# A change to a kernel

A Trainium2 kernel in Tile. Each change is traced through the code before it is run; then its result is given, and at the end why.

## The inputs

From the reference program:

~~~python
D_MODEL = 1024
BATCH = 1
SEQ = 2048
DEPTH = 1
CHUNK = 64
NORM_EPS = 1e-6
ATT_HEADS = 8
ATT_HEAD_DIM = 64
ATT_WIDTH = ATT_HEADS * ATT_HEAD_DIM
LEFT_CHUNKS = 8
BAND_CHUNKS = LEFT_CHUNKS + 1
MAX_REL_DIST = 256
N_REL = 2 * MAX_REL_DIST + 1
MLSTM_HEADS = 4
MLSTM_HEAD_DIM = 128
MLSTM_WIDTH = MLSTM_HEADS * MLSTM_HEAD_DIM
CONV_WIDTH = 4
D_FF = 4 * D_MODEL
IN_SIZES = (ATT_WIDTH, ATT_WIDTH, ATT_WIDTH,
            MLSTM_WIDTH, MLSTM_WIDTH, MLSTM_WIDTH, MLSTM_WIDTH,
            MLSTM_HEADS, MLSTM_HEADS,
            D_MODEL, D_MODEL)
D_IN = 3 * ATT_WIDTH + 4 * MLSTM_WIDTH + 2 * MLSTM_HEADS + 2 * D_MODEL
kernel_name = "hybrid_gated_chunkattn_mlstm_block"
_drawn_inputs = setup_inputs
def setup_inputs(seed: int = 0) -> dict:
    key = jax.random.key(seed)
    ks = jax.random.split(key, 16)
    f32 = jnp.float32
    nrm = lambda k, shape, scale: jax.random.normal(k, shape, f32) * scale
    return {
        "x": nrm(ks[0], (BATCH, SEQ, D_MODEL), 1.0),
        "mix_norm_g": 1.0 + nrm(ks[1], (DEPTH, D_MODEL), 0.02),
        "w_in": nrm(ks[2], (DEPTH, D_MODEL, D_IN), D_MODEL ** -0.5),
        "conv_w": nrm(ks[3], (DEPTH, CONV_WIDTH, 2 * MLSTM_WIDTH), CONV_WIDTH ** -0.5),
        "conv_b": nrm(ks[4], (DEPTH, 2 * MLSTM_WIDTH), 0.01),
        "b_igate": nrm(ks[5], (DEPTH, MLSTM_HEADS), 0.1),
        "b_fgate": 3.0 + 3.0 * jax.random.uniform(ks[6], (DEPTH, MLSTM_HEADS), f32),
        "rel_bias": nrm(ks[7], (DEPTH, ATT_HEADS, N_REL), 0.2),
        "mh_norm_g": 1.0 + nrm(ks[8], (DEPTH, MLSTM_WIDTH), 0.02),
        "w_att_proj": nrm(ks[9], (DEPTH, ATT_WIDTH, D_MODEL), ATT_WIDTH ** -0.5),
        "w_mlstm_proj": nrm(ks[10], (DEPTH, MLSTM_WIDTH, D_MODEL), MLSTM_WIDTH ** -0.5),
        "w_out": nrm(ks[11], (DEPTH, D_MODEL, D_MODEL), D_MODEL ** -0.5),
        "ffn_norm_g": 1.0 + nrm(ks[12], (DEPTH, D_MODEL), 0.02),
        "w_up": nrm(ks[13], (DEPTH, D_MODEL, D_FF), D_MODEL ** -0.5),
        "w_down": nrm(ks[14], (DEPTH, D_FF, D_MODEL), D_FF ** -0.5),
        "final_norm_g": 1.0 + nrm(ks[15], (D_MODEL,), 0.02),
    }
def setup_inputs(seed=0):
    import zlib
    import numpy as np
    out = dict(_drawn_inputs(seed))
    spreads = {}
    factors = {'mix_norm_g': 4.739,
     'conv_b': 64.0,
     'b_igate': 200.0,
     'rel_bias': 6.763,
     'mh_norm_g': 78.421,
     'ffn_norm_g': 11.096,
     'final_norm_g': 22.894}
    for name, (base, spread) in spreads.items():
        noise = np.random.default_rng([zlib.crc32(name.encode()), seed]).standard_normal(out[name].shape)
        drawn = base * np.exp(spread * noise) if base else spread * noise
        out[name] = __import__('jax').numpy.asarray(drawn.astype(out[name].dtype))
    for name, factor in factors.items():
        out[name] = (out[name] * factor).astype(out[name].dtype)
    return out
~~~

## The kernel

This version passes the check below. Parts that the changes do not touch are left out, as marked.

~~~python
import collections
import concourse.bass as bass
import concourse.tile as tile
# ... lines 4 to 10 stand in the diff
D = 1024
S = 2048
T = 512
NB = S // T
NT = T // P
KT = D // P
AH, AD = 8, 64
MH = 4
FF = 4096
EPS = 1e-6
MID = (EPS * 1024 / 128) ** 0.5
NEG = -1e30
# ... lines 23 to 45 left out
class Event:
    def __init__(self):
        self.at = None
class Pool:
    def __init__(self, items):
        self.free = [((0.0, "sp"), n, i) for n, i in enumerate(items)]
        self.n = len(items)
# ... lines 53 to 64 left out
class Flow:
# ... lines 66 to 68 left out
    LAT = dict(pe=dict(act=190.0, dve=190.0, pool=190.0),
               act=dict(pe=220.0, act=130.0, dve=130.0, pool=180.0),
               dve=dict(pe=220.0, act=130.0, dve=130.0, pool=155.0), pool=dict(pe=290.0, act=130.0, dve=60.0),
               sp=dict())
# ... lines 73 to 78 left out
    def spawn(self, gen, prio=2):
        th = Thread(gen, prio, self.count, self.now)
        self.count += 1
        self._step(th, None)
    def set(self, ev):
        ev.at = self.now
    def put(self, pool, *items, late=0.0):
        for i in items:
            pool.free.append(((self.now[0] + late, self.now[1]), pool.n, i))
            pool.n += 1
            if isinstance(pool, Banks):
                pool.dense.discard(id(i))
# ... lines 91 to 176 left out
def act_ns(n, ps=False, ap=0):
    return (51 if ps else 93) + 0.834 * n + 93 * ap
def dve_ns(n):
    return 70 + 1.042 * n
# ... lines 181 to 184 left out
class Layer:
    LATE = 4000.0
    def __init__(self, tc, pool, psum, io):
        self.tc, self.nc, self.io = tc, tc.nc, io
        self.fl = Flow()
        self.make_tiles(pool, psum)
    def make_tiles(self, pool, psum):
# ... lines 192 to 194 left out
        self.wsplit = Pool([f32r(f"wsp{i}", 2, 1024) for i in range(3)])
        self.wraw = Pool([f32(f"wraw{i}", 1024) for i in range(4)])
# ... lines 197 to 212 stand in the diff
        self.ghead = f32("ghead", MH)
# ... lines 214 to 221 stand in the diff
                   ("lf", "a", "e", "d", "s", "s2", "p", "bc", "bl", "u", "um", "ml", "mt")}
        self.gf = [f32(f"g_gf{i}", NT, 8) for i in range(NB - 1)]
        self.rq = f32("r_q", 2, NT)
        self.rows = [None, None]
        self.rin = [f32(f"r_in{b}", NT) for b in range(NB)]
        self.ex = f32("g_ex", 4, 16)
        self.rec_room, self.sum_room = Pool([0] * N_REC), Pool([0])
        self.hs = Pool([f32(f"hs{i}", 8, NT) for i in range(2)])
        self.rr = {n: f32(f"r_{n}", NT) for n in ("z0", "z1")}
    def setup(self):
        nc, io = self.nc, self.io
        nc.vector.memset(self.half, -0.5)
        nc.vector.memset(self.ones, 1.0)
        (bk,) = yield "get", self.banks, 1
        yield "pe", 0
        for _ in range(10):
# ... lines 238 to 245 left out
        yield "sp", 700, 2000
        nc.sync.dma_start(self.const, io["consts"].rearrange("p (a b) -> p a b", a=2))
        self.fl.set(self.ev_const)
    def setup_late(self):
# ... lines 250 to 278 stand in the diff
        for h in range(MH):
            nc.vector.memset(self.cst[h], 0.0)
        for i in range(2):
            nc.vector.memset(self.cum[i], -3e38)
    def weights(self):
        part = lambda q, m: ("part", (q, m))
# ... lines 285 to 287 left out
        yield from (part(Q_IN[IN_FIRST[0]], m) for m in range(7))
# ... lines 289 to 307 left out
    def loader(self):
        fl, io = self.fl, self.io
# ... lines 310 to 337 left out
    def sum_w(self, q, after=()):
        fl, V = self.fl, self.nc.vector
        yield "get", self.sum_room, 1
        for h in range(2):
# ... lines 342 to 345 left out
            kept = [Event() for _ in range(4)]
# ... lines 347 to 349 left out
            for n, dst, x, y in ((0, a, c, a), (2, c, d, c), (1, a, d, a), (3, b, b, a)):
                if n == 1:
                    yield "wait", [kept[0]]
# ... lines 353 to 355 left out
            yield "wait", kept
# ... lines 357 to 363 left out
    def split_w(self, i, src, raw, sent=None):
# ... lines 365 to 373 left out
        self.fl.put(self.wraw, raw, late=self.LATE)
    def split_first(self, src, raw, sent):
        fl, nc = self.fl, self.nc
# ... lines 377 to 379 left out
        for k, ev in enumerate(evs):
# ... lines 381 to 399 left out
        fl, nc = self.fl, self.nc
# ... lines 401 to 408 left out
        fl, V = self.fl, self.nc.vector
# ... lines 410 to 437 left out
        fl.put(self.wraw, d, late=self.LATE)
        yield "wait", [spilt[1]]
        yield from sub(3, a, c, a)
        fl.put(self.wraw, c, late=self.LATE)
        yield from self.split_now(i + 5, b)
        yield "wait", [spilt[2]]
        fl.put(self.wraw, b, late=self.LATE)
        yield from self.split_now(i + 6, a)
        yield "wait", [spilt[3]]
        fl.put(self.wraw, a, late=self.LATE)
# ... lines 448 to 452 left out
    def mm3(self, ps, lh, ll, rh, rl, first, last):
        mm = self.nc.tensor.matmul
        mm(ps, lh, rh, start=first, stop=False)
        mm(ps, lh, rl, start=False, stop=False)
        mm(ps, ll, rh, start=False, stop=last)
    def token_tiles(self, srcs, evs, after, release=False):
        fl = self.fl
# ... lines 460 to 482 left out
        fl = self.fl
# ... lines 484 to 495 left out
    def quad(self, A, aev, after, release):
        fl = self.fl
        bank, clear = {}, {}
        mm = self.nc.tensor.matmul
        for m, z in enumerate(PLACES):
            w = yield from self.next_w()
            wv = w.rearrange("p a (k n c) -> p a k n c", k=4, n=2)
            for n in range(2):
# ... lines 504 to 506 left out
                else:
                    yield "wait", [clear[z, n]]
                ps = bank[z, n]
                for k in range(4):
                    if aev[m][k] is not None:
                        yield "wait", [aev[m][k]]
# ... lines 513 to 521 left out
    def product(self, p, m, A, aev, bank, clear, release):
        fl = self.fl
        mm = self.nc.tensor.matmul
        new = clear is None
        for kk in range(1 if p is None else 2):
# ... lines 527 to 529 left out
            for n in range(2):
                if new and kk == 0:
                    bank += (yield "dense", self.banks, 1)
                elif kk == 0:
                    yield "wait", [clear[n]]
                ps = bank[n]
                for k in range(4 if p is None else 2):
                    g = 2 * kk + k
                    yield "wait", [aev[m][g]]
# ... lines 539 to 545 left out
                    else:
                        a = a[:, :, (2 * p + n) * P:(2 * p + n + 1) * P]
                        for x, y in ((0, 0), (1, 0), (0, 1)):
                            mm(ps, a[:, y], wv[:, x, k], start=start and x == y == 0,
                               stop=stop and y == 1, skip_group_check=True)
            fl.put(self.wsplit, w)
        if release is not None:
            fl.put(release, *A[m])
    def in_far(self, A, aev, ring):
# ... lines 555 to 561 stand in the diff
                got = [[[None, None] for _ in range(2)] for _ in IN_ORDER]
                gev = [[E2() for _ in range(2)] for _ in IN_ORDER]
                room = Pool([0] * (4 + 2 * g))
# ... lines 565 to 570 left out
            for i, name in enumerate(IN_ORDER):
# ... lines 572 to 589 left out
                bank, clear = [], E2()
                yield from self.product(p, batch[0], A, aev, bank, None, release)
                if g == 0:
                    t, tev, other = [None, None], E2(), []
                    for n in range(2):
                        fl.spawn(self.park_first(n, t, tev[n], bank[n], clear[n], o), 1)
                    yield from self.product(p, batch[1], A, aev, other, None, release)
                    for n in range(2):
                        fl.spawn(self.park_u2(i, n, t, tev[n], other[n], kept[i][0][n], o), 1)
                    yield from self.product(p, batch[2], A, aev, bank, clear, release)
# ... lines 600 to 612 stand in the diff
                             self.finish_far(finish, n, "a22", 1, got[i], gev[i], bank[n], clear[n], o, room), 1)
                yield from self.product(p, batch[1], A, aev, bank, clear, release)
# ... lines 615 to 625 stand in the diff
        (t[n],) = yield "get", self.ctx, 1
        yield "act!", act_ns(512, True)
        self.nc.scalar.copy(t[n][:, o:o + 512], ps)
        self.fl.set(clear)
# ... lines 630 to 644 left out
    def unpark(self, g, kept, got, gev, room):
        for i, name in enumerate(IN_ORDER):
            o = off(name)
            for x in range(g)[::-1]:
                for n in range(2):
                    yield "get", room, 1
                    yield "wait", [kept[i][x][n]]
# ... lines 652 to 674 left out
        fl = self.fl
# ... lines 676 to 681 left out
    def reserve(self, room, n, after=None):
        if after is not None:
            yield "wait", [after]
        for _ in range(n):
            self.fl.put(room, *(yield "get", self.rpool, 1))
    def down(self, s, m, ring, A, aev, blocks, room):
        fl = self.fl
        mm = self.nc.tensor.matmul
        bank = {}
        for c in range(4):
# ... lines 692 to 698 left out
            for q in range(2):
                w = yield from self.next_w()
                wv = w.rearrange("p a (k n c) -> p a k n c", k=4, n=2)
                for n in range(2):
# ... lines 703 to 705 left out
                    for k in range(4):
                        yield "wait", [aev[m, c][k]]
# ... lines 708 to 715 left out
    def dense(self):
        fl = self.fl
        self.banks.want = 4
# ... lines 719 to 728 left out
        self.banks.want = 0
# ... lines 730 to 750 left out
        for s in range(NS):
# ... lines 752 to 757 left out
            for i in range(N_F):
# ... lines 759 to 763 left out
                if i == N_F - 2:
                    D = {}, {(m, c): [Event() for _ in range(4)] for m in ORDER for c in range(4)}
# ... lines 766 to 789 left out
        fl = self.fl
# ... lines 791 to 795 left out
    def project(self, b, room):
        fl, B = self.fl, self.blk[b]
        none = [None] * KT
        gates = {}
# ... lines 800 to 802 left out
        for j in range(4):
            att = {}
            fl.set(go[j + 1])
            for x in range(2):
                bks = yield from self.pair_tile(B["mix"][4 * x:4 * x + 4], none, "get")
# ... lines 808 to 815 left out
        fl = self.fl
# ... lines 817 to 829 left out
    def merge(self, b, x, j, bk, gates, att):
        fl, V = self.fl, self.nc.vector
        yield "wait", [gates[x, j][1]]
# ... lines 833 to 847 left out
    def norm_in(self, b):
        fl, nc = self.fl, self.nc
        B = self.blk[b]
        r, ev = self.rin[b], [Event() for _ in range(KT)]
        (slot,) = yield "get", self.sc, 1
        tot = slot[0]
# ... lines 854 to 860 left out
        yield "wait", ev
        (bk,) = yield "get", self.banks, 1
        yield "pe~", 900
        for t in range(NT):
            nc.tensor.matmul(bk[:, 2 * t:2 * t + 2], tot[:, t * P:(t + 1) * P], self.ones,
                             start=True, stop=True)
        fl.put(self.sc, slot)
        yield "dve", 75
# ... lines 869 to 875 stand in the diff
        fl, nc = self.fl, self.nc
        for b in (2, 3):
            r, q = self.rin[b], self.rq
            for t in range(NT):
                for g in range(2):
# ... lines 881 to 884 left out
                    nc.sync.dma_start(x5, self.io["x"][row:row + P, g * T:g * T + T])
                    yield "act", act_ns(T, ap=1)
                    nc.scalar.activation(x5, x5, AF.Square, accum_out=q[:, g, t:t + 1])
                    fl.put(self.temp, x)
            yield "dve", 75
# ... lines 890 to 896 stand in the diff
        fl, nc = self.fl, self.nc
# ... lines 898 to 913 left out
    def square_in(self, b, k, x, tot, ev):
        fl, nc = self.fl, self.nc
# ... lines 916 to 932 left out
        if k > 0:
            yield "wait", [ev[k - 1]]
# ... lines 935 to 938 left out
    def split(self, src, dst, scale=1.0):
# ... lines 940 to 951 left out
        fl, B = self.fl, self.blk[b]
# ... lines 953 to 975 left out
    def head(self, b, h, vs, k, q):
        fl, nc, B = self.fl, self.nc, self.blk[b]
        j, rows = h // 2, slice(h % 2 * 64, h % 2 * 64 + 64)
# ... lines 979 to 1012 left out
        fl, nc = self.fl, self.nc
# ... lines 1014 to 1027 left out
    def unit(self, b, h, u, k, q, bias, done):
        fl, nc, B = self.fl, self.nc, self.blk[b]
# ... lines 1030 to 1039 left out
        for kt in range(min(first.values()), i0 + 6):
            use = [i for i in prob if first[i] <= kt <= i + 4]
# ... lines 1042 to 1059 left out
    def weigh(self, b, h, u, pieces, slots, pev, done):
        fl, nc, B = self.fl, self.nc, self.blk[b]
        i0 = 2 * u
        yield "wait", [B["vp_ev"][h // 2]]
        yield "wait", [pev[0]]
        (bk,) = yield "get", self.banks, 1
# ... lines 1066 to 1068 left out
        for pc, sl, ev in zip(pieces, slots, pev):
            yield "wait", [ev]
# ... lines 1071 to 1083 left out
        (tmp,) = yield "get", self.temp, 1
# ... lines 1085 to 1107 left out
        fl, B = self.fl, self.blk[b]
# ... lines 1109 to 1113 left out
        fl, B = self.fl, self.blk[b]
# ... lines 1115 to 1125 left out
        B = self.blk[b]
# ... lines 1127 to 1129 left out
        B = self.blk[b]
        B["mix"] = yield "get", room, 8
        self.fl.set(B["mix_got"])
    def scores(self, b, i, k, q, bias, sct, ev):
        fl, nc = self.fl, self.nc
# ... lines 1135 to 1140 left out
        bks = yield "get", self.banks, halves
# ... lines 1142 to 1165 left out
    def turn(self, piece, slot, prob, first, ev):
        fl, nc = self.fl, self.nc
        (bk,) = yield "get", self.banks, 1
# ... lines 1169 to 1171 left out
        for kt, use in piece:
            for i in use:
                c = (kt - first[i]) * P
                nc.tensor.transpose(bk[:, o:o + P], prob[i][0][:, c:c + P], self.ident)
                o += P
        yield "act", act_ns(o, True)
        nc.scalar.copy(slot[:, 0, :o], bk[:, :o])
        yield "dve", dve_ns(o)
# ... lines 1180 to 1186 stand in the diff
            yield "wait", [self.blk[0]["gates"]]
        (tmp,) = yield "get", self.temp, 1
        if more:
            (add,) = yield "get", self.temp, 1
            yield "wait", [self.gate_ev]
            yield "sp", 800, 2000
# ... lines 1193 to 1202 stand in the diff
            fl.put(self.temp, add)
        yield "pe~", 436
        for c in range(NT):
            nc.tensor.transpose(bk[:, c * 40:c * 40 + 40], tmp[:40, c * P:(c + 1) * P], self.ident[:40, :40])
        gf = self.gf[b % 3]
        gv = bk[:, :160].rearrange("p (a b) -> p a b", a=NT)
        for n in (0, 32):
            yield "dve", 100
            V.tensor_add(gf, gv[:, :, n:n + 8], gf if n else self.bif)
# ... lines 1212 to 1222 stand in the diff
            for k in range(4):
                yield "pe", 433
                for j in range(2):
                    self.nc.tensor.matmul(bk[:40], self.gw[:, k0 + k], A[m][k][:, j],
                                          start=start and x == k == j == 0,
# ... lines 1228 to 1241 stand in the diff
        v4 = lambda n: sm[n].rearrange("p (a b) -> p a b", a=NT)
        gf = self.gf[b % 3]
        ig, fg = gf[:, :, 0:4], gf[:, :, 4:8]
        yield "dve", 85
        V.scalar_tensor_tensor(v4("a"), fg, -1.0, fg, op0=ALU.mult, op1=ALU.max)
# ... lines 1247 to 1250 left out
        V.tensor_scalar(d, e, 2.0, None, op0=ALU.add)
# ... lines 1252 to 1263 left out
        V.scalar_tensor_tensor(p, p, 1.0, s, op0=ALU.add, op1=ALU.mult)
# ... lines 1265 to 1307 left out
        ex = self.ex
# ... lines 1309 to 1317 left out
        nc.scalar.activation(ex, ex, AF.Exp)
        yield "dve", 85
        V.tensor_scalar(ex[:, 1], ex[:, 1], 0.5, None, op0=ALU.mult)
        yield "dve", 85
        V.tensor_scalar(ex[:, 2], ex[:, 2], C1, None, op0=ALU.mult)
# ... lines 1323 to 1335 stand in the diff
            yield "get", self.rec_room, 1
            (r,) = yield "get", self.rpool, 1
# ... lines 1338 to 1341 left out
    def gates_far(self, b):
        yield "wait", [self.blk[b]["gf"]] + (self.blk[b - 1]["rec_ev"] if b > 0 else [])
        (bk,) = yield "get", self.banks, 1
# ... lines 1345 to 1354 stand in the diff
            nc.sync.dma_start(to[:, :512], self.mfar[b].ap()[x])
            fl.set(B["qk_ev"][x])
        yield "wait", self.mv_ev[b]
        yield "sp", 800, 2000
        nc.sync.dma_start(mvv[:, :, :128], self.mvfar[b].ap()[:, :, h * P:(h + 1) * P].rearrange("t p c -> p t c"))
        fl.set(B["mvh_ev"][h])
    def evac_mv(self, b, t, bk):
        fl = self.fl
# ... lines 1363 to 1365 left out
        self.nc.scalar.mul(x[:, :512], bk, self.rin[b][:, t:t + 1])
        fl.put(self.banks, bk)
        yield from self.store(self.mvfar[b].ap()[t], x[:, :512], self.mv_ev[b][t], self.temp, x)
    def rec_head(self, b, h, r):
        fl, nc, B = self.fl, self.nc, self.blk[b]
# ... lines 1371 to 1393 stand in the diff
        fl.put(self.banks, bk)
        yield "wait", [B["qk_ev"][h]]
        (bk,) = yield "get", self.banks, 1
        yield "pe~", 220 * NT
        for c in range(NT):
            sl = slice(c * P, (c + 1) * P)
# ... lines 1400 to 1403 left out
        yield "wait", [B["mvh_ev"][h]]
        mv = [mv.rearrange("p (c n) -> p c n", c=NT)[:, c] for c in range(NT)]
        (hs,) = yield "get", self.hs, 1
        ndv = nd.rearrange("p (c n) -> p c n", c=NT)
        nev = [Event() for _ in range(NT)]
        for c in range(NT):
# ... lines 1410 to 1422 stand in the diff
        yield "dve", 85
        V.scalar_tensor_tensor(hs[:, 0], den, -1.0, den, op0=ALU.mult, op1=ALU.max)
        yield "dve", 85
        V.tensor_tensor(hs[:, 0], hs[:, 0], exh, op=ALU.max)
# ... lines 1427 to 1443 left out
        yield "wait", [self.m_ev[b, 2 * MH + h]]
        yield "sp", 800, 2000
        nc.sync.dma_start(og[:, :512], self.mfar[b].ap()[2 * MH + h])
        (bk,) = yield "get", self.banks, 1
# ... lines 1448 to 1454 left out
        if self.direct(b, 4 + h):
# ... lines 1456 to 1458 left out
            fl.put(self.ctx, kt)
        else:
            fl.spawn(self.keep_mix(b, 4 + h, self.mixd.ap()[b, 4 + h], kt[:, :512], self.ctx, kt), 1)
        fl.put(self.ctx, *[x for x in B["ctx"][h][3:] if x is not kt])
# ... lines 1463 to 1474 stand in the diff
        nc.scalar.activation(tmp[:, :P], nd[:, :P], AF.Square, accum_out=hs[:, 2, c:c + 1])
        fl.put(self.temp, tmp)
        fl.set(ev)
    def take_x(self, s, k, A, aev, ready, read):
        return self.take_parts(self.x_row(s, ready), 1.0, k, self.splitter(k, A, aev, 1.0), aev, read=read, ahead=True, pool=self.ctx)
# ... lines 1480 to 1495 left out
    def kept_row(self, src, kept, queue, g=None):
        def load(b, j, a):
            yield "wait", [kept[b][j]]
# ... lines 1499 to 1508 left out
        return self.take_parts(load, 0.5, k, self.splitter(k, A, aev, 0.5), aev, ahead=True)
# ... lines 1510 to 1512 left out
    def take_parts(self, load, scale, k, give, evs, read=None, ahead=False, pool=None):
        fl, V = self.fl, self.nc.vector
# ... lines 1515 to 1551 left out
    def take_split(self, src, m, k, A, aev, scale=1.0, pool=None):
        (r,) = yield "get", pool or self.rpool, 1
        A[m][k] = r
        yield from self.split(src, r, scale)
        self.fl.set(aev[m][k])
    def combine(self, finish, o=0):
        fl, nc = self.fl, self.nc
        held = [{}, {}]
        ev = [{n: Event() for n in ("p1", "p5", "u2")} for _ in range(2)]
# ... lines 1561 to 1567 left out
        def summed(n, name, to, ps, clear):
            yield "wait", [ev[n][name]]
# ... lines 1570 to 1580 left out
        def after(m, n, ps):
            clear = None if m in (1, 4, 6) else Event()
# ... lines 1583 to 1598 left out
    def spread(self, tiles, evs, k, to, scale=1.0):
# ... lines 1600 to 1603 left out
        fl, V = self.fl, self.nc.vector
# ... lines 1605 to 1634 left out
        fl, nc = self.fl, self.nc
# ... lines 1636 to 1660 left out
        fl, nc = self.fl, self.nc
# ... lines 1662 to 1673 left out
    def after_in(self, s, name):
        fl, nc = self.fl, self.nc
        def finish(n, which, t, ps):
# ... lines 1677 to 1679 left out
            if name in ("q", "k"):
                to, ev = (self.qfar, self.q_ev) if name == "q" else (self.kfar, self.k_ev)
# ... lines 1682 to 1690 left out
            if name == "mo":
# ... lines 1692 to 1694 left out
                dst, ev = self.mfar[b].ap()[2 * MH + j], self.m_ev[b, 2 * MH + j]
            else:
                x, j = name[:2] == "gm", 4 * hi + 2 * int(name[2]) + n
                dst, ev = self.gd[b].ap()[int(x), j], self.g_ev[int(x), b, j]
# ... lines 1699 to 1701 left out
        fl, nc = self.fl, self.nc
# ... lines 1703 to 1727 left out
    def after_out(self, s, q, U):
        fl, nc = self.fl, self.nc
        V = nc.vector
        where = WHERE
        xt = [{w: None for w in where} for _ in range(2)]
        ev = [{w: Event() for w in where} for _ in range(2)]
# ... lines 1734 to 1748 left out
        def add(n, w, done, ps, clear):
            yield "wait", [ev[n][w]]
# ... lines 1751 to 1763 left out
        def after(m, n, ps):
            clear = None if m in (1, 4, 6) else Event()
# ... lines 1766 to 1770 left out
    def x2_tile(self, s, h, j, x, ht, w, hev, spread):
        fl, nc = self.fl, self.nc
        B = self.blk[2 * s + h]
        x5 = x[:, :512]
        kept = Event()
# ... lines 1776 to 1785 left out
        yield "wait", [kept]
        fl.put(self.ctx, x)
    def store(self, dst, src, ev, pool=None, item=None, queue="sp"):
        yield queue, 800, 2000
        self.nc.sync.dma_start(dst, src)
        self.fl.set(ev)
        if pool is not None:
            self.fl.put(pool, item)
    def norm_mid(self, s, h):
        fl, nc, B = self.fl, self.nc, self.blk[2 * s + h]
        (tot,) = yield "get", self.bias, 1
        summed = [Event() for _ in range(KT)]
        yield "wait", B["x2"]
        for j in range(KT):
# ... lines 1800 to 1808 stand in the diff
        yield from self.store(self.midd.ap()[2 * s + h], tot[:, :512], B["mid"], self.bias, tot)
    def square_kept(self, src, j, x, tot, summed, scale=1.0):
        x5 = x[0][:, :512]
        yield "sp", 800, 2000
# ... lines 1813 to 1821 left out
    def take_u(self, s, ring, A, aev, after=None):
        fl = self.fl
        if after is not None:
            yield "wait", [after]
        for _ in range(N_RING[s]):
# ... lines 1827 to 1834 left out
        yield "wait", aev[ORDER[-1], 3]
# ... lines 1836 to 1842 left out
        fl, nc = self.fl, self.nc
# ... lines 1844 to 1859 left out
    def residual(self, s):
        fl, nc = self.fl, self.nc
        done = []
        for o, h in ((0, 0), (4, 1), (0, 1), (4, 0)):
            yield "wait", [self.blk[2 * s + h]["mid"], self.acc_ev[s][o, h]]
# ... lines 1865 to 1876 left out
        V = self.nc.vector
# ... lines 1878 to 1888 left out
    def add_down(self, s, m, j, ps):
        fl, nc = self.fl, self.nc
        V = nc.vector
# ... lines 1892 to 1897 left out
        else:
            yield "wait", [self.t_ev[s][ORDER[ORDER.index(m) - 1]][j]]
            lo, mid, far = (j, 0), (hi, 0), (hi, 1)
# ... lines 1901 to 1915 left out
    def final(self, s):
        fl, nc = self.fl, self.nc
        E = lambda n: [Event() for _ in range(n)]
# ... lines 1919 to 1945 left out
        fl, nc = self.fl, self.nc
# ... lines 1947 to 1969 left out
    def final_mid(self, b, tot, done):
        yield "wait", [self.blk[b]["mid"]]
# ... lines 1972 to 1974 left out
        self.nc.scalar.activation(tot, tot, AF.Square, scale=MID)
# ... lines 1976 to 1980 left out
    def final_late(self):
        fl = self.fl
        for h in range(2):
            (slot,) = yield "get", self.sc, 1
            tot = slot[0]
            yield "wait", self.fin_ev[h]
            summed, ready, sent = [Event() for _ in range(KT + 1)], Event(), []
            for j in range(KT + 1):
                (x,) = yield "get", self.sc, 1
                of, scale = (self.fin[h].ap()[j], 1.0) if j < KT else (self.midd.ap()[h], MID)
# ... lines 1991 to 1998 left out
        fl, nc = self.fl, self.nc
# ... lines 2000 to 2018 left out
        fl, nc = self.fl, self.nc
        yield "wait", summed[:1] if s > 0 else summed
        (bk,) = yield "get", self.banks, 1
# ... lines 2022 to 2053 left out
        fl, nc = self.fl, self.nc
# ... lines 2055 to 2057 left out
        (bk,) = yield "get", self.banks, 1
# ... lines 2059 to 2086 left out
    def build(self):
        fl, nc = self.fl, self.nc
        E = lambda n: [Event() for _ in range(n)]
# ... lines 2090 to 2094 left out
        far = lambda name, *shape: [f32d(f"{name}{b}", *shape) for b in range(NB)]
        self.mvfar = far("mvfar", NT, P, 512)
        self.qfar, self.kfar = far("qfar", 4, 2, P, T), far("kfar", 4, 2, P, T)
        self.mfar, self.gd = far("mfar", 3 * MH, P, T), far("gate", 2, KT, P, T)
        self.ypd = far("yp", KT, P, T)
# ... lines 2100 to 2106 stand in the diff
        self.wi, self.ev_w0 = 0, Event()
        self.wtile = {}
        self.wev, self.wgot = collections.defaultdict(Event), collections.defaultdict(Event)
        self.td_ev = {q: E(2) for q in SUMS.values()}
        self.t_ev = [[E(4) for _ in range(7)] for _ in range(NS)]
# ... lines 2112 to 2122 left out
        self.blk = []
        for b in range(NB):
# ... lines 2125 to 2131 stand in the diff
        fl.spawn(self.norm_in(1), 0)
        fl.spawn(self.loader(), 0)
# ... lines 2134 to 2137 left out
def _layout(np, p):
# ... lines 2139 to 2144 left out
    tiles += [tok(w_in, i, _X["mv"]) for i in range(4)]
# ... lines 2146 to 2157 left out
    for name in sorted((n for n in Q_IN if Q_IN[n] >= N_Q), key=Q_IN.get):
        c = inputs[name]
        wide = 4 if name[:2] == "ga" else 2
        w = np.concatenate([w_in[:, c:c + 2 * P], np.zeros((D, 2 * P), np.float32),
                            w_in[:, c + wide * P:c + (wide + 2) * P], np.zeros((D, 2 * P), np.float32)], axis=1)
# ... lines 2163 to 2171 stand in the diff
    return dict(
        w=np.stack(tiles),
        wf=np.stack(quads),
        x=x,
# ... lines 2176 to 2182 stand in the diff
        b_i=p["b_igate"], b_f=p["b_fgate"],
        ghead=cols(p["mh_norm_g"][0]),
        rb=np.concatenate([rel[:, 129:513], np.repeat(rel[:, 512:], 384, axis=1)], axis=1),
    )
def kernel(**inputs):
# ... lines 2188 to 2193 left out
    io = {k[3:]: nc.dram_tensor(k, a.shape, mybir.dt.from_np(a.dtype), kind="ExternalInput").ap()
          for k, a in arrays.items()}
    io["out"] = nc.dram_tensor("out_x", (S, D), F32, kind="ExternalOutput").ap()
# ... lines 2197 to 2220 left out
~~~

## The check

Each version is built for the chip and then run in the instruction-level simulator with its race detector on. The run must end, and the outputs must be finite and agree with the reference within bounds. A version can fail by a data race, a semaphore race, a deadlock, NaN or inf, wrong values, a read of memory that it has not written, or a refusal by the build. The simulator fills memory that was never written with NaN and refuses most reads of bytes that still belong to an earlier tile. Tile gives a tile its slot at its first write; tiles of one tag take their slots in the order in which the code first writes them, while other ready work may be reordered; a deadlock over slots is found when the kernel is built. The race detector takes semaphore waits and drains, with what follows from them, as order. Queue order serves between TensorE's matmuls and transposes, except in the row-tile case below; on another engine it does not order a compute instruction's write after an earlier compute instruction's read, whatever the distance. It also counts as data races, when nothing orders them, two engines on one PSUM bank and 32-partition quadrant, reads included; two matmuls from different row tiles of one tiling mode into one bank and quadrant; and two Pool instructions in which different Q7 cores both read or both write the same 16 partitions, the cores being counted from each operand's start partition. A wait on an engine's compute instruction covers its earlier compute instructions. Most reads of SBUF or PSUM bytes last written under another tensor's name are refused, padding included.

## Change 1, to the kernel above

~~~diff
--- before.py
+++ after.py
@@ -4,7 +4,6 @@
 from concourse import mybir
 F32 = mybir.dt.float32
 F32R = mybir.dt.float32r
-BF16 = mybir.dt.bfloat16
 AF = mybir.ActivationFunctionType
 ALU = mybir.AluOpType
 P = 128
@@ -197,16 +196,13 @@
         self.rpool = Pool([f32r(f"r{i}", 2, T) for i in range(28)])
         self.bias = Pool([f32(f"bias{i}", 640) for i in range(2)])
         self.sc = Pool([(f32(f"sc{i}", 640), f32(f"scs{i}", 4)) for i in range(4)])
-        self.temp = Pool([f32(f"tmp{i}", 516) for i in range(6)])
+        self.temp = Pool([f32(f"tmp{i}", 512) for i in range(6)])
         self.ctx = Pool([f32(f"ctx{i}", 516) for i in range(16)])
         self.banks = Banks([psum.tile([P, 512], F32, name=f"bank{i}") for i in range(8)])
         self.const = f32("const", 2, P)
         self.ident, self.tri = self.const[:, 0], self.const[:, 1]
         self.ones = f32("ones", 2)
-        self.identb = pool.tile([P, P], BF16, name="identb")
-        self.maskb = pool.tile([P, 1, P], BF16, name="maskb")
-        self.gw = f32r("gw", KT, 40)
-        self.sel = f32("sel", 8)
+        self.gw = f32r("gw", KT + 4, 40)
         self.bif = f32("bif", NT, 8)
         self.cvw = f32("cvw", 8, 5)
         self.gcol = f32("gcol", 3, KT)
@@ -214,8 +210,7 @@
         self.half = f32("half", 4)
         self.hist = f32("hist", 8, 3)
         self.cst = [f32(f"cst{h}", 129) for h in range(MH)]
-        self.mtt = f32r("mtt", T)
-        self.nsel = f32r("nsel", 8)
+        self.part, self.onesr = f32r("part", T), f32r("onesr", 2)
         self.cum = [pool.tile([16, 192], F32, name=f"cum{i}") for i in range(2)]
         self.ms = f32("ms", NT + 1, MH)
         self.sm = {n: f32(f"g_{n}", 16) for n in
@@ -250,29 +245,25 @@
         nc, io, fl = self.nc, self.io, self.fl
         yield "wait", [self.x_sent[6], self.ev_const]
         (raw,) = yield "get", self.temp, 1
-        gwr = raw[:, :64].rearrange("p (a b) -> p a b", a=KT)
+        gwr = raw[:, :96].rearrange("p (a b) -> p a b", a=KT + 4)
         yield "sp", 60, 2200
         nc.sync.dma_start(raw[:, :64], io["gw"])
         yield "dve", 300
-        zero = raw[:, 64:384]
-        nc.vector.memset(zero, 0.0)
-        nc.vector.tensor_copy(self.gw.rearrange("p a b -> p (a b)"), zero)
+        nc.vector.memset(raw[:, 96:336], 0.0)
+        for a in range(0, KT + 4, 6):
+            nc.vector.tensor_copy(self.gw[:, a:a + 6].rearrange("p a b -> p (a b)"), raw[:, 96:336])
+        nc.vector.tensor_sub(raw[:, 64:96], raw[:, 32:64], raw[:, 0:32])
         nc.vector.tensor_copy(self.gw[:, :, 0:8], gwr)
         nc.vector.tensor_sub(self.gw[:, :, 32:40], gwr, self.gw[:, :, 0:8].bitcast(F32))
-        nc.vector.memset(raw[:, :512], 0.0)
-        nc.vector.tensor_copy(self.mtt, raw[:, :512])
+        nc.vector.tensor_copy(self.onesr, self.ones)
         fl.put(self.temp, raw)
         yield "sp", 300, 2200
-        nc.sync.dma_start(self.sel, io["sel"])
         nc.sync.dma_start(self.bif[:, 0, 0:4], io["b_i"].to_broadcast([P, 4]))
         nc.sync.dma_start(self.bif[:, 0, 4:8], io["b_f"].to_broadcast([P, 4]))
         nc.sync.dma_start(self.cvw, io["cvw"].rearrange("p (a b) -> p a b", a=8))
         nc.sync.dma_start(self.ghead, io["ghead"])
         yield "dve", 1000
         nc.vector.tensor_copy(self.bif[:, 1:, :], self.bif[:, 0:1, :].to_broadcast([P, NT - 1, 8]))
-        nc.vector.tensor_copy(self.identb, self.ident)
-        nc.vector.tensor_scalar(self.maskb[:, 0], self.tri, 1.0, -NEG, op0=ALU.subtract, op1=ALU.mult)
-        nc.vector.tensor_scalar(self.nsel, self.sel, -1.0, None, op0=ALU.mult)
         nc.vector.tensor_scalar(self.ghead, self.ghead, 0.5, None, op0=ALU.mult)
         nc.vector.memset(self.hist, 0.0)
         nc.vector.memset(self.ms, 0.0)
@@ -555,7 +546,6 @@
         fl = self.fl
         E2 = lambda: [Event(), Event()]
         kept = [[E2(), E2()] for _ in IN_ORDER]
-        gclear = Event()
         self.banks.want = 4
         for g, batch in enumerate(BATCHES):
             if g < 2:
@@ -600,13 +590,9 @@
                     for n in range(2):
                         fl.spawn(self.finish_ps(finish, n, bank[n]), 1)
                     if i == 1:
-                        (gbk,) = yield "get", self.banks, 1
-                        yield from self.gate_mm(gbk, A, ((0, 0),), True, False)
-                        fl.spawn(self.gates_kept(gbk, gclear), 1)
-                    if i == 2:
-                        yield "wait", [gclear]
-                        yield from self.gate_mm(gbk, A, ((1, 4),), False, True)
-                        fl.spawn(self.gates(2, gbk), 1)
+                        (bk,) = yield "get", self.banks, 1
+                        yield from self.gate_mm(bk, A, ((0, 0), (1, 4)), True, True)
+                        fl.spawn(self.gates(2, bk), 1)
                     continue
                 for n in range(2):
                     fl.spawn(self.park_v(i, n, got[i], gev[i], bank[n], clear[n], kept[i][1][n], o) if g == 1 else
@@ -615,11 +601,10 @@
                 for n in range(2):
                     fl.spawn(self.finish_far(finish, n, "a12" if g == 1 else "a21", 0, got[i], gev[i], bank[n], None,
                                              o, room), 1)
-                if g == 2 and i == 1:
-                    (one, two) = yield "get", self.banks, 2
-                    yield from self.gate_mm(one, A, ((6, 4),), True, True)
-                    yield from self.gate_mm(two, A, ((5, 0),), True, True)
-                    fl.spawn(self.gates(3, one, two, True), 1)
+                if i == 1:
+                    (bk,) = yield "get", self.banks, 1
+                    yield from self.gate_mm(bk, A, ((2, 0),) if g == 1 else ((6, 8),), True, True)
+                    fl.spawn(self.gates_kept(bk) if g == 1 else self.gates(3, bk, True), 1)
         self.banks.want = 0
         fl.put(self.rpool, *(yield "get", ring, 8))
     def park_first(self, n, t, tev, ps, clear, o):
@@ -869,7 +854,7 @@
         nc.vector.tensor_scalar(r, bk[:, :2 * NT].rearrange("p (t a) -> p t a", a=2)[:, :, 0], 1.0 / D, EPS,
                                 op0=ALU.mult, op1=ALU.add)
         fl.put(self.banks, bk)
-        yield "pool", 960
+        yield "pool", 2400
         nc.gpsimd.tensor_tensor(r, r, self.half, op=ALU.pow)
         fl.set(self.ev_r[b])
     def stats_far(self):
@@ -890,7 +875,7 @@
             nc.vector.tensor_add(r, q[:, 0], q[:, 1])
             yield "dve", 75
             nc.vector.tensor_scalar(r, r, 1.0 / D, EPS, op0=ALU.mult, op1=ALU.add)
-            yield "pool", 960
+            yield "pool", 5000
             nc.gpsimd.tensor_tensor(r, r, self.half, op=ALU.pow)
             fl.set(self.ev_r[b])
     def rows_far(self, s, ready, read):
@@ -1180,7 +1165,7 @@
         nc.vector.tensor_sub(slot[:, 1, :o], bk[:, :o], slot[:, 0, :o].bitcast(F32))
         fl.put(self.banks, bk)
         fl.set(ev)
-    def gates(self, b, bk, less=None, more=False):
+    def gates(self, b, bk, more=False):
         fl, nc, B = self.fl, self.nc, self.blk[b]
         V = nc.vector
         if b == 3:
@@ -1193,10 +1178,6 @@
             nc.sync.dma_start(add[:40, :512], self.gated.ap())
         yield "act", act_ns(512, True)
         nc.scalar.copy(tmp[:40, :512], bk[:40])
-        if less is not None:
-            yield "dve", dve_ns(512)
-            V.tensor_sub(tmp[:40, :512], tmp[:40, :512], less[:40])
-            fl.put(self.banks, less)
         if more:
             yield "dve", dve_ns(512)
             V.tensor_add(tmp[:40, :512], tmp[:40, :512], add[:40, :512])
@@ -1212,11 +1193,11 @@
         fl.put(self.temp, tmp)
         fl.put(self.banks, bk)
         fl.set(B["gf"])
-    def gates_kept(self, bk, clear):
+    def gates_kept(self, bk):
         (tmp,) = yield "get", self.temp, 1
         yield "act", act_ns(512, True)
         self.nc.scalar.copy(tmp[:40, :512], bk[:40])
-        self.fl.set(clear)
+        self.fl.put(self.banks, bk)
         yield from self.store(self.gated.ap(), tmp[:40, :512], self.gate_ev, self.temp, tmp)
     def gate_mm(self, bk, A, use, start, stop):
         for x, (m, k0) in enumerate(use):
@@ -1228,14 +1209,12 @@
                                           stop=stop and x == len(use) - 1 and k == 3 and j == 1, skip_group_check=True)
     def gates_in(self, A, aev):
         fl = self.fl
-        for b, use in ((0, (((0, 0), (1, 4)),)), (1, (((0, 0), (6, 4)), ((5, 0),)))):
-            bks = []
-            for part in use:
-                for m, _ in part:
-                    yield "wait", aev[m]
-                bks += (yield "get", self.banks, 1)
-                yield from self.gate_mm(bks[-1], A, part, True, True)
-            fl.spawn(self.gates(b, *bks), 1)
+        for b, use in ((0, ((0, 0), (1, 4))), (1, ((2, 0), (6, 8)))):
+            for m, _ in use:
+                yield "wait", aev[m]
+            (bk,) = yield "get", self.banks, 1
+            yield from self.gate_mm(bk, A, use, True, True)
+            fl.spawn(self.gates(b, bk), 1)
     def gates_rest(self, b, bk):
         fl, nc, B, sm = self.fl, self.nc, self.blk[b], self.sm
         V = nc.vector
@@ -1323,13 +1302,12 @@
         yield "pe~", 428
         for c in range(NT):
             nc.tensor.transpose(bk[:MH, c * P:(c + 1) * P], sm["mt"][:, c * MH:(c + 1) * MH], self.ident)
+        (tmp,) = yield "get", self.temp, 1
         yield "act", act_ns(512, True)
-        nc.scalar.copy(self.mtt[:MH], bk[:MH])
-        yield "dve", dve_ns(512)
-        yield "dve", 85
-        V.tensor_sub(self.mtt[32:32 + MH], bk[:MH], self.mtt[:MH].bitcast(F32))
+        nc.scalar.copy(tmp[:MH, :512], bk[:MH])
         fl.put(self.banks, bk)
         fl.set(B["gates"])
+        fl.spawn(self.store(self.mtd.ap()[b], tmp[:MH, :512], B["rows"], self.temp, tmp), 1)
     def recurrence(self, b):
         fl, B = self.fl, self.blk[b]
         for h in range(MH):
@@ -1345,10 +1323,14 @@
         yield from self.gates_rest(b, bk)
     def load_rec(self, b, h):
         fl, nc, B = self.fl, self.nc, self.blk[b]
-        q, k, mv = (B["ctx"][h][n] for n in (0, 1, 6))
+        q, k, w, mv = (B["ctx"][h][n] for n in (0, 1, 3, 6))
         mvv = mv.rearrange("p (c n) -> p c n", c=NT)
         yield "pool", 120
         nc.gpsimd.memset(mvv[:, :, 128:129], 1.0)
+        yield "wait", [B["rows"]]
+        yield "sp", 800, 2000
+        nc.sync.dma_start(w[:, :512], self.mtd.ap()[b, h:h + 1].to_broadcast([P, T]))
+        fl.set(B["row_ev"][h])
         for to, x in ((k, MH + h), (q, h)):
             yield "wait", [self.m_ev[b, x]]
             yield "sp", 800, 2000
@@ -1371,23 +1353,22 @@
         V, mm = nc.vector, nc.tensor.matmul
         q, k, _, w, kt, nd, mv = B["ctx"][h]
         ex, cst = self.ex, self.cst[h]
-        yield "wait", [B["gates"]]
-        (bk,) = yield "get", self.banks, 1
-        yield "pe", 440
-        mm(bk.rearrange("p (c t) -> p c t", c=NT), self.identb, self.maskb.to_broadcast([P, NT, P]), start=True, stop=False)
-        mm(bk, self.nsel[:, h:h + 1].to_broadcast([P, P]), self.mtt, start=False, stop=True)
+        yield "wait", [B["gates"], B["row_ev"][h]]
         for c in range(NT):
             n = c * MH + h
             yield "act", act_ns(128, True, 1)
-            nc.scalar.activation(w[:, c * P:(c + 1) * P], bk[:, c * P:(c + 1) * P], AF.Exp,
+            nc.scalar.activation(w[:, c * P:(c + 1) * P], w[:, c * P:(c + 1) * P], AF.Exp, scale=-1.0,
                                  bias=self.sm["u"][:, n:n + 1])
-        fl.put(self.banks, bk)
+        yield "pool", 1000
+        nc.gpsimd.affine_select(out=w[:, :512], in_=w[:, :512], pattern=[[0, NT], [1, P]], compare_op=ALU.is_ge,
+                                fill=0.0, base=0, channel_multiplier=-1)
         yield "wait", [B["qk_ev"][MH + h]]
         (bk,) = yield "get", self.banks, 1
-        yield "pe~", 107 * NT
-        for c in range(NT):
+        kept = NT - 1 if b == NB - 1 else NT
+        yield "pe~", 107 * kept
+        for c in range(kept):
             nc.tensor.transpose(bk[:, c * P:(c + 1) * P], k[:, c * P:(c + 1) * P], self.ident)
-        for c in range(NT):
+        for c in range(kept):
             n = c * MH + h
             yield "act", act_ns(128, True, 1)
             nc.scalar.mul(kt[:, c * P:(c + 1) * P], bk[:, c * P:(c + 1) * P], ex[:, 2, n:n + 1])
@@ -1410,13 +1391,17 @@
             n = c * MH + h
             sl = slice(c * P, (c + 1) * P)
             (bk,) = yield "get", self.banks, 1
-            yield "pe~", 660
+            old = b > 0 or c > 0
+            yield "pe~", 220 * (1 + old + (c < kept))
             mm(bk[:, 0:129], w[:, sl], mv[c], start=True, stop=True)
-            mm(bk[:, 130:259], kt[:, sl], mv[c], start=True, stop=True)
-            mm(bk[:, 260:389], q[:, sl], cst, start=True, stop=True)
-            fl.spawn(self.rec_out(n, bk, ndv[:, c], hs, c, nev[c]), 1)
-            yield "dve", 265
-            V.scalar_tensor_tensor(cst, cst, ex[:, 3, n:n + 1], bk[:, 130:259], op0=ALU.mult, op1=ALU.add)
+            if c < kept:
+                mm(bk[:, 130:259], kt[:, sl], mv[c], start=True, stop=True)
+            if old:
+                mm(bk[:, 260:389], q[:, sl], cst, start=True, stop=True)
+            fl.spawn(self.rec_out(n, bk, ndv[:, c], hs, c, nev[c], old), 1)
+            if c < kept:
+                yield "dve", 265
+                V.scalar_tensor_tensor(cst, cst, ex[:, 3, n:n + 1], bk[:, 130:259], op0=ALU.mult, op1=ALU.add)
         yield "wait", nev
         den = ndv[:, :, 128]
         exh = ex[:, 0].rearrange("p (c m) -> p c m", c=NT)[:, :, h]
@@ -1463,12 +1448,15 @@
         fl.put(self.rpool, r)
         fl.put(self.rec_room, 0)
         fl.set(B["rec_ev"][h])
-    def rec_out(self, n, bk, nd, hs, c, ev):
+    def rec_out(self, n, bk, nd, hs, c, ev, old):
         fl, nc = self.fl, self.nc
         yield "act", act_ns(129, True, 1)
-        nc.scalar.mul(nd, bk[:, 260:389], self.ex[:, 1, n:n + 1])
-        yield "dve", dve_ns(129)
-        nc.vector.tensor_add(nd, bk[:, 0:129], nd)
+        if old:
+            nc.scalar.mul(nd, bk[:, 260:389], self.ex[:, 1, n:n + 1])
+            yield "dve", dve_ns(129)
+            nc.vector.tensor_add(nd, bk[:, 0:129], nd)
+        else:
+            nc.scalar.copy(nd, bk[:, 0:129])
         fl.put(self.banks, bk)
         (tmp,) = yield "get", self.temp, 1
         yield "act", act_ns(128, False, 1)
@@ -1800,9 +1788,16 @@
             (x,) = yield "get", self.sc, 1
             fl.spawn(self.square_kept(self.x2d[2 * s + h].ap()[j], j, x, tot[:, :512], summed), 3)
         yield "wait", summed
+        yield "act", act_ns(512)
+        nc.scalar.copy(self.part, tot[:, :512])
         (bk,) = yield "get", self.banks, 1
-        yield "pe~", 900
-        nc.tensor.matmul(bk, self.ones[:, 0:1].to_broadcast([P, P]), tot[:, :512], start=True, stop=True)
+        for x in range(2):
+            yield "pe", 227
+            nc.tensor.matmul(bk, self.onesr[:, 0:1].to_broadcast([P, P]), self.part, start=x == 0, stop=x == 1,
+                             skip_group_check=True)
+            if x == 0:
+                yield "dve", dve_ns(512)
+                nc.vector.tensor_sub(self.part, tot[:, :512], self.part.bitcast(F32))
         yield "dve", dve_ns(512)
         nc.vector.tensor_scalar(tot[:, :512], bk, 1.0 / D, EPS, op0=ALU.mult, op1=ALU.add)
         fl.put(self.banks, bk)
@@ -2100,7 +2095,7 @@
         self.mixd = f32d("mix", NB, 8, P, T)
         self.parkd = f32d("park", len(IN_ORDER), 2, 2, P, T)
         self.xud = f32d("xu", 7, 4, P, T)
-        self.gated = f32d("gatepart", 40, T)
+        self.gated, self.mtd = f32d("gatepart", 40, T), f32d("mrow", NB, MH, T)
         self.fin_ev = [E(KT) for _ in range(2)]
         self.fin = [f32d(f"fin{h}", KT, P, T) for h in range(2)]
         self.ud = f32d("u", 4, 7, 4, P, T)
@@ -2125,7 +2120,7 @@
             self.blk.append(dict(
                 xg=[], xg_ev=Event(), xn=E(KT), x2=E(KT), kq_all=Event(), begun=Event(), how={}, mix_got=Event(), head_done=E(AH), gates=Event(), ctx={},
                 qk_ev=E(2 * MH), mix=[None] * 8, mix_ev=E(8), mixed=E(8), mix_left=[4] * 4 + [1] * 4, rec_ev=E(MH),
-                mid=Event(), vo={}, vn={}, vp_ev=E(4), mvh_ev=E(MH), gf=Event(), heads_left=[2] * 4))
+                mid=Event(), vo={}, vn={}, vp_ev=E(4), mvh_ev=E(MH), row_ev=E(MH), rows=Event(), gf=Event(), heads_left=[2] * 4))
         fl.spawn(self.setup(), 0)
         fl.spawn(self.norm_in(0), 0)
         fl.spawn(self.sum_w(SUMS[0, 0], self.w_sent), 1)
@@ -2163,9 +2158,6 @@
         quads.append(quad(w, 0, 0))
     x = p["x"][0]
     eye = np.eye(P, dtype=np.float32)
-    sel = np.zeros((P, 8), np.float32)
-    for j in range(8):
-        sel[j, j] = sel[32 + j, j] = 1.0
     cols = lambda v: v.reshape(-1, P).T
     conv = np.concatenate([p["conv_w"][0], p["conv_b"]], axis=0)
     rel = p["rel_bias"][0]
@@ -2176,7 +2168,6 @@
         xt=x.reshape(NB, T, KT, P).transpose(0, 2, 3, 1),
         gw=w_in[:, _X["i"]:_X["i"] + 8].reshape(KT, P, 8).transpose(1, 0, 2).reshape(P, 64),
         consts=np.concatenate([eye, np.triu(np.ones((P, P), np.float32))], axis=1),
-        sel=sel,
         gcol=np.concatenate([cols(p["mix_norm_g"][0]), cols(p["ffn_norm_g"][0]),
                              cols(p["final_norm_g"])], axis=1),
         cvw=conv.reshape(5, 8, P).transpose(2, 1, 0).reshape(P, 40),
~~~

### Trace

1. Hunks in order.
- Tiles: `temp` goes 516→512 columns. `identb`, `maskb`, `sel`, `mtt`, `nsel` go. `gw` grows to 12 groups of 40. `part`, `onesr` are new.
- `setup_late`: groups 8..11 of `gw` are built by a subtraction.
- `in_far`: the gate bank spanning two products goes. g=1 keeps `(2,0)`, g=2 uses `(6,8)`.
- `norm_in`, `stats_far`: cost numbers only.
- `gates`, `gates_kept`, `gates_in`: the `less` bank and `clear` event go.
- `gates_rest`: `mt` goes to DRAM `mtd`. `load_rec`: the row is broadcast back into `w`.
- `rec_head`: mask by `affine_select` after Exp; skipped matmuls at the first and last chunks. `rec_out`: a branch `old`.
- `norm_mid`: two f32r matmuls. `build` and `_layout`: events, `mtd`, no `sel`.

2. Space per partition: `gw` +640 B; `identb` and `maskb` −512; `sel` −32; `nsel`→`onesr` −24; `temp` −96; `part` replaces `mtt`. The net is −24 B before padding. Growth is negligible.

3. `setup_late`. The DMA fills `raw[:, :64]`, the sub writes 64:96 from 32:64 minus 0:32, and the memset writes 96:336, which is 240 = 6×40. The loop runs a=0 and a=6 and covers all 12 groups. `gwr` reads 0:96, all written. Groups 8..11 hold W2−W1. `raw` is 512 wide. `onesr` copies `ones`, 2 columns, set in `setup`.

4. Gate algebra. The old block 1 was A0·W1 + A6·W2 − A5·W1. It gives A6 = A22 and A5 = A11−A21, the Winograd S3. The new one is A2·W1 + A6·(W2−W1), right if A2 = A21+A22, the S1 of the same scheme. Block 3 adds the `gated` partial from A2 to A6 with groups 8..11, the same identity. The lines forming A[2] and BATCHES are left out; the usual seven products place S1 next to S4 in the second batch, which fits park_v and "a12". Nothing printed contradicts it.

5. `gates_kept(bk)` now frees its bank after the copy, and `gates(3, bk, True)` binds `more=True` in the shortened signature. `gate_ev` is waited on before `add` is loaded. In `gates_in`, aev[2] and aev[6] are awaited. Is A[2] still held then? The old code used A[0] and A[5] after aev[6], but the release lines are left out.

6. `temp` at 512: printed users take at most 512 columns. The use in `weigh` is left out.

7. Row path. ScalarE copies `bk[:MH]` into `tmp[:MH, :512]`, and the store writes `mtd[b]` and sets `rows`. `load_rec` waits on `rows`, broadcasts `mtd[b, h:h+1]` to 128 partitions and sets `row_ev[h]`. `rec_head` waits on `row_ev[h]`. The write is traced before the read, and Tile supplies the semaphore. Could `rows` wait on something behind `load_rec`? Block b's gates wait for `rec_ev` of b−1, not for block b. No cycle shows.

8. The edge chunks. At b=3, `kept`=3: transposes and `kt` scaling cover c=0..2, and `kt` and `cst` for c=3 are not touched. For c=3, columns 130:259 are neither written nor read. At b=0, c=0, `old` is False: 260:389 is skipped and `nd` is a copy of 0:129; `cst` was zero, so the value is equal. At b=0, c=1 all three matmuls run. Each bank sees start=True matmuls on separate columns, no accumulation, as the old code had.

9. `affine_select`: value = t − p with pattern [[0,4],[1,128]], multiplier −1. It keeps t ≥ s, equal to `np.triu`. The operand is in SBUF, so GpSimd may touch it. Finite masked entries become 0.

10. What does Exp produce in the masked half before the select? Formerly the bank held mask −1e30 minus mt, so the exponent there was hugely negative. Now `activation(w, w, AF.Exp, scale=-1.0, bias=u)` evaluates exp(u_s − mt_t) for every s and t, including s > t. mt is the running maximum only over s ≤ t, so nothing bounds u_s − mt_t above when s > t.

11. Size. u_s is the input gate minus the accumulated log forget. `mix_norm_g` is about 4.739, w_in columns have unit norm on average, so gate preactivations have spread about 4.7. The forget bias lies in 3..6. For bias near 3.6 the mean −logsigmoid is 4.74·0.129 ≈ 0.61, plus about 0.10 from the rounded corner: near 0.71 per token. Over 127 tokens that is about 90, with a spread near 20, plus an input-gate spread of several units. Float32 Exp overflows at 88.7. With 16 chunks and 4 heads, some corner s≈127, t≈0 exceeds it almost surely. The constant `b_igate` cancels wherever mt is itself a running maximum of u.

12. Can a clamp close this? u and mt come from left-out lines, but a clamp lowering u_s relative to a past mt would also spoil the kept half, where the same u_s is needed. The Trainium skill states that Exp of +Inf is +Inf and names no clamp for large finite inputs. So +inf is written by ScalarE into `w` and read by `affine_select`. The select replaces it by 0, so the matmul and the output may still be finite. The infinity nevertheless arises on the way.

13. `norm_mid`: `part` is one shared tile and there are yields between copy, matmul, sub and matmul. Two overlapping calls would mix their totals. The `bias` pool has two slots and the spawn lines are left out, so overlap is not shown. In a single call, the first matmul reads the rounded value, the sub overwrites it with the residue, and Tile orders that against the read. `start=x==0` opens the group.

14. Ranking. The overflow of Exp on the entries with s > t follows from the input factors on nearly every seed and schedule. The `part` overlap is only possible. If an infinity that is masked immediately is tolerated, no other printed line fails, and the version would pass. The forecast is that a non-finite intermediate in `w` is met first, with real doubt over whether it is stopped there.

Verdict before the run: it produces NaN or inf (chance of passing: 42 in 100).

### Result

The version produced NaN or inf.

~~~text
NonfiniteError: dt.float32@ctx4_116_set:[[516, 128], [1, 128]]_acted has 522 nonfinite elements, 3.18603515625%
~~~

## Trying a fix

Steps 10 to 12 found it: ScalarE's Exp writes a 128-by-128 chunk of `w`, likely tile `ctx4`; 522 of its 16384 values, 3.186%, are nonfinite. The mask must precede Exp, because `affine_select` afterwards comes too late for the check.

~~~diff
--- before.py
+++ after.py
@@ -1355,4 +1355,7 @@
         ex, cst = self.ex, self.cst[h]
         yield "wait", [B["gates"], B["row_ev"][h]]
+        yield "pool", 1000
+        nc.gpsimd.affine_select(out=w[:, :512], in_=w[:, :512], pattern=[[0, NT], [1, P]], compare_op=ALU.is_ge,
+                                fill=-NEG, base=0, channel_multiplier=-1)
         for c in range(NT):
             n = c * MH + h
@@ -1360,7 +1363,4 @@
             nc.scalar.activation(w[:, c * P:(c + 1) * P], w[:, c * P:(c + 1) * P], AF.Exp, scale=-1.0,
                                  bias=self.sm["u"][:, n:n + 1])
-        yield "pool", 1000
-        nc.gpsimd.affine_select(out=w[:, :512], in_=w[:, :512], pattern=[[0, NT], [1, P]], compare_op=ALU.is_ge,
-                                fill=0.0, base=0, channel_multiplier=-1)
         yield "wait", [B["qk_ev"][MH + h]]
         (bk,) = yield "get", self.banks, 1
~~~

Masked entries of `w` become 1e30 before `scale=-1.0`, so Exp sees about -1e30, as in the old kernel, and gives 0. Kept entries have u no larger than mt, so Exp stays bounded there. No tile, bank or event is added. What weighs against a pass is what the first fault may hide: overlapping calls of `norm_mid` on the shared `part`, or the release of `A[2]` before the gate products, both resting on unprinted lines. Chance of passing: 84 in 100.

The patched version passed the check.

The run confirms that masking before Exp removes the nonfinite values within the check; the patched version was not run on a chip. The patch cures the fault and gives up nothing of the change. "The mask must precede Exp" is too strong: capping each exponent at 0 before Exp, with the select kept after it, would also bound it. That kept entries have "u no larger than mt" is a guess at left-out lines.

## Why change 1 failed

The deciding rule comes from the message, whose name ends in `_acted`: the check looks at the output of ScalarE's activation, so an infinity that Exp produces fails even when the next instruction overwrites it. Before the change, `self.maskb` protected these lines: it put −1e30 into the exponent of the 8128 masked entries of each chunk ahead of Exp.

On a chip (not run) the old order would likely leave a finite result, since the select's code replaces those entries by position rather than multiplying them.

The trace in hindsight. The real cause was reached. Steps 10 and 11 decided it, and their numbers hold: 0.61 + 0.10 per token, about 90 over 127 tokens. The space net of −24 B in step 2 also holds. One statement is false: step 12 says that the Trainium skill names no clamp for large finite inputs, but its page "ScalarE: Activation LUTs" says that the profile stage clamps out-of-range inputs to ±max. The verdict does not fall with it, since the message shows nonfinite values. The result settles the doubt of steps 12 and 14, whether an infinity masked at once is tolerated: it is not. Step 12's view that no clamp in the kernel intervenes rested on left-out lines for u and mt, and the message agrees with it. Steps 4 and 5 rested on left-out lines for A[2]; the patched version keeps those lines and passes. Step 13's possible overlap on `self.part` stands unchanged in the patched version, which passed, so no mixing of totals put its outputs out of bounds.

To carry over. When a causal mask moves from before an Exp to after it, bound the exponent on the entries to be masked, since a running maximum covers only the kept ones. In this check an overflow in the result of ScalarE's activation counts even when the next instruction discards it.
